# A change to a kernel

A Trainium2 kernel in raw Bass. Each change is traced through the code before it is run; then its result is given, and at the end why.

## The inputs

From the reference program:

~~~python
D_MODEL = 1024
BATCH = 1
SEQ = 1024
DEPTH = 1
MIX_WIDTH = D_MODEL
GDN_WIDTH = MIX_WIDTH // 2
GDN_HEAD_DIM = 64
GDN_HEADS = GDN_WIDTH // GDN_HEAD_DIM
GDN_CHUNK = 64
CONV_K = 5
SGU_WIDTH = MIX_WIDTH - GDN_WIDTH
SGU_GROUPS = 4
SGU_GROUP_DIM = SGU_WIDTH // SGU_GROUPS
SGU_CHUNK = 128
FF_DIM = 4 * D_MODEL
EPS = 1e-6
SPLIT_SIZES = (GDN_WIDTH, GDN_WIDTH, GDN_WIDTH, GDN_WIDTH,
               GDN_HEADS, GDN_HEADS, GDN_HEADS, GDN_HEADS,
               SGU_WIDTH, SGU_WIDTH)
SPLIT_POINTS = tuple(int(s) for s in np.cumsum(SPLIT_SIZES)[:-1])
IN_COLS = sum(SPLIT_SIZES)
_first_inputs = first_inputs
_narrow_inputs = first_inputs
CHUNK = 64
SSM_WIDTH = D_MODEL // 2
SSM_GROUP = 16
SSM_GROUPS = SSM_WIDTH // SSM_GROUP
SSM_STATE = 64
CONV_WIDTH = D_MODEL // 2
CONV_K_2 = 3
FFN_HIDDEN = ((8 * D_MODEL // 3 + 255) // 256) * 256
IN_COLS_2 = SSM_WIDTH + 3 * CONV_WIDTH + 2 * D_MODEL
ALPHA = (2.0 * DEPTH) ** 0.25
BETA = (8.0 * DEPTH) ** -0.25
def setup_inputs(seed=0):
    out = dict(first_inputs(seed))
    for name, value in second_inputs(seed + 1).items():
        if name != "x":
            out[name + "_2"] = value
    return out
def setup_inputs(seed=0):
    import zlib
    import numpy as np
    out = dict(_drawn_inputs(seed))
    spreads = {}
    factors = {'glu_b_2': 2.921}
    for name, (base, spread) in spreads.items():
        noise = np.random.default_rng([zlib.crc32(name.encode()), seed]).standard_normal(out[name].shape)
        drawn = base * np.exp(spread * noise) if base else spread * noise
        out[name] = __import__('jax').numpy.asarray(drawn.astype(out[name].dtype))
    for name, factor in factors.items():
        out[name] = (out[name] * factor).astype(out[name].dtype)
    return out
~~~

## The kernel

This version passes the check below. Parts that the changes do not touch are left out, as marked.

~~~python
from contextlib import ExitStack
import numpy as np
import concourse.bass as bass
from concourse import mybir
F32 = mybir.dt.float32
F32R = mybir.dt.float32r
ALU = mybir.AluOpType
ACT = mybir.ActivationFunctionType
AX_X = mybir.AxisListType.X
P = 128
SEQ = 1024
D = 1024
NT = SEQ // P
KT = D // P
BANKS = 8
HEADS, HD = 8, 64
GW = HEADS * HD
CONV_K = 5
SG = 4
FF = 4096
EPS = 1e-6
LN_EPS = 1e-5
ALPHA = 2.0 ** 0.25
W2 = 512
WT = W2 // P
SSM_C = 16
SSM_G = W2 // SSM_C
SSM_P = 64
SUB = 8
GE = 4
SSM_ROUNDS = SSM_G // GE
# ... lines 32 to 77 left out
G_NORM2 = G_WOUT + 16
G_FF = G_NORM2 + 16
FF_ROUND = 24
FF_ROUNDS = FF // 512
# ... lines 82 to 92 stand in the diff
G_LN1 = G_WO + 16
G_F2 = G_LN1 + 16
F2_ROUND = 24
def build(nc, A, out, consts):
    with ExitStack() as ctx:
        def sem(name):
            return ctx.enter_context(nc.semaphore(name))
        WORDS = 52736
        arena = (nc.sbuf_base + 31) // 32 * 32
        sb = ctx.enter_context(nc.sbuf_tensor("sb", [P, WORDS], F32))
        ps = ctx.enter_context(nc.psum_tensor("ps", [P, BANKS, 512], F32))
        def area(at, *shape, parts=P):
            size = int(np.prod(shape))
            assert at + size <= WORDS
            v = sb[0:parts, at:at + size]
            if len(shape) == 2:
                v = v.rearrange("p (a b) -> p a b", b=shape[1])
            elif len(shape) == 3:
                v = v.rearrange("p (a b c) -> p a b c", b=shape[1], c=shape[2])
            return v
# ... lines 113 to 118 left out
        AT_X, AT_H, AT_W, AT_WORK, AT_CONST = 0, 8192, 16384, 24576, 46336
        X = area(AT_X, NT, D)
        H = area(AT_H, KT, SEQ)
        ring = [area(AT_W, 8, 512), area(AT_W + 4096, 8, 512)]
# ... lines 123 to 125 left out
        at = AT_CONST + MASKS * P
# ... lines 127 to 145 left out
        SU = area(AT_X + 4096, NT, GW)
        SV = area(AT_WORK + 12288, NT, GW)
        O = SV
# ... lines 149 to 171 left out
        S = [area(TMP + 4096 + 256 * d, 4, HD) for d in range(2)]
# ... lines 173 to 194 left out
        fft = [plain_area(f"fft{b}", AT_WORK + 20480 + 512 * b, 512) for b in range(2)]
        xn = area(AT_WORK + 8192, NT, D)
        BZ = area(AT_WORK, WT, SEQ)
        U = area(AT_WORK + 4096, NT, W2)
        YA = area(AT_WORK + 4096, WT, SEQ)
# ... lines 200 to 206 stand in the diff
        hids = [split_area(f"hid_{n}", AT_WORK + 2048 * q, 2, SEQ) for q, n in enumerate(("hi", "lo"))]
        ws2 = [[split_area(f"v{b}_{n}", AT_WORK + 4096 + 4096 * b + 2048 * q, 2048) for q, n in enumerate(("hi", "lo"))]
               for b in range(3)]
        wraw2 = [plain_area(f"vraw{b}", AT_WORK + 16384 + 2048 * b, 2048) for b in range(3)]
        hg = [plain_area(f"hg{b}", AT_WORK + 16384 + 6144 + 512 * b, 512) for b in range(2)]
        assert AT_WORK + 16384 + 6144 + 1024 <= AT_CONST + 2 * LEVELS * P
        at2 = AT_CONST
        bias_col = area(at2, 28)
# ... lines 215 to 220 stand in the diff
        (s_lr, s_li, s_dt, s_x, s_k, s_r, s_e, s_mag, s_th, s_sin, s_cos, s_half, s_den, s_nr, s_fr, s_fi,
         s_phi, s_r8, s_t1, s_t2) = (small(n) for n in range(20))
        at2 += 640
        pw_re = area(at2, 9, SSM_G, parts=SSM_P)
# ... lines 225 to 234 left out
        v_re, v_im = (area(sm + 1024 + 576 * n, GE, 9 * SSM_C, parts=SSM_P) for n in range(2))
        kall = area(sm + 2176, GE, P, parts=SSM_C)
        toep = area(sm + 2688, GE, P)
        wl_re, wl_im = (area(sm + 3200 + 256 * n, GE, SSM_P) for n in range(2))
        e_re, e_im = (area(sm + 3712 + 512 * n, GE, P, parts=SSM_P) for n in range(2))
        r8 = area(sm + 4736, GE, P, parts=SSM_P)
        d_re, d_im = (area(sm + 5248 + 512 * n, GE, P, parts=SSM_P) for n in range(2))
        uT = area(sm + 6272, GE, P)
# ... lines 243 to 247 left out
        yt = area(T2 + 1152, GE, P)
        b2_in = sem("b2_in")
# ... lines 250 to 252 left out
        ssm_own = sem("ssm_own")
        ssm_pre = sem("ssm_pre")
        ssm_w = sem("ssm_w")
        ssm_k = sem("ssm_k")
        ssm_u = sem("ssm_u")
        ssm_angle = sem("ssm_angle")
# ... lines 259 to 266 stand in the diff
        ln_sum = sem("ln_sum")
        ln_mean = sem("ln_mean")
        ln_sq = sem("ln_sq")
        ln_scaled = sem("ln_scaled")
# ... lines 271 to 275 left out
        full = [sem(f"full{b}") for b in range(BANKS)]
        drained = [sem(f"drained{b}") for b in range(BANKS)]
        consts_in = sem("consts_in")
        x_in = sem("x_in")
        slab_in = [sem(f"slab_in{b}") for b in range(2)]
# ... lines 281 to 326 left out
        def where(start, k, i=None, per=0):
            g = start + k
            use = g // BANKS
            return g % BANKS, (use if i is None else i * (per // BANKS) + use)
        def wait_full(eng, start, k, i=None, per=0):
            b, use = where(start, k, i, per)
            eng.wait_ge(full[b], use + 1)
            return b
        def wait_drained(eng, start, k, i=None, per=0):
            b, use = where(start, k, i, per)
            eng.wait_ge(drained[b], use + 1)
        def wait_bank(eng, start, k, i=None, per=0):
            b, use = where(start, k, i, per)
            if i is not None or use > 0:
                eng.wait_ge(drained[b], use)
            return b
# ... lines 343 to 351 left out
        def at_round(start, i, per):
            return (start + i * per, {}) if isinstance(i, int) else (start, dict(i=i, per=per))
        def rounds(eng, count, body):
            with eng.Fori(0, count - 1) as i:
                body(i, False)
            body(count - 1, True)
# ... lines 358 to 372 left out
        def _(sp):
# ... lines 374 to 388 left out
            for n, c0 in enumerate(slab_cols):
                if n >= 2:
                    wait_full(sp, *slab_last[n - 2])
                sp.dma_start(ring[n % 2], w_in[:, c0:c0 + 512].rearrange("(k p) n -> p k n", p=P)
                             ).then_inc(slab_in[n % 2], 16)
# ... lines 394 to 399 left out
            for h in range(2):
                sp.dma_start(ring[h], w_out[:, 512 * h:512 * h + 512].rearrange("(k p) n -> p k n", p=P)
                             ).then_inc(slab_in[h], 16)
# ... lines 403 to 430 left out
            last_ff = G_FF + (FF_ROUNDS - 1) * FF_ROUND
            wi2 = A["w_in_2"].rearrange("(k p) n -> p k n", p=P)
            wait_full(sp, last_ff, 7)
            sp.dma_start(ring[0], wi2[:, :, 0:512]).then_inc(slab_in[0], 16)
# ... lines 435 to 441 stand in the diff
            sp.dma_start(s_x, A["log_dt"].partition_broadcast(SSM_P)).then_inc(ssm_in, 16)
            for dst, name in ((b_re, "b_re"), (b_im, "b_im"), (c_re, "c_re"), (c_im, "c_im")):
                sp.dma_start(dst, A[name]).then_inc(ssm_in, 16)
            sp.dma_start(iota, A["counts"].partition_broadcast(SSM_P)).then_inc(ssm_in, 16)
            sp.dma_start(d_row, A["ssm_d"].partition_broadcast(P)).then_inc(ssm_in, 16)
            sp.dma_start(u_row, A["b_in"].rearrange("(a n) -> a n", a=1)[0, 0:W2].partition_broadcast(P)).then_inc(ssm_in, 16)
# ... lines 448 to 464 stand in the diff
                wait_full(sp, G_MRG - MRG_ROUND, 13, i, MRG_ROUND)
                sp.dma_start(ring[1][:, :, 0:256], wi2[:, :, bass.ds(i * 256 + 2048, 256)]).then_inc(slab_in[1], 16)
                sp.dma_start(ring[1][:, :, 256:512], wi2[:, :, bass.ds(i * 256 + 3072, 256)]).then_inc(slab_in[1], 16)
                wait_full(sp, G_MRG - MRG_ROUND, 15, i, MRG_ROUND)
                sp.dma_start(ring[0][:, 0:4, 0:256].rearrange("p k (n c) -> p k n c", c=4), wsv[:, :, bass.ds(i * 64, 64), :]).then_inc(slab_in[0], 16)
                sp.dma_start(ring[0][:, 0:4, 256:512].rearrange("p k (n c) -> p k n c", c=4), wcv[:, :, bass.ds(i * 64, 64), :]).then_inc(slab_in[0], 16)
# ... lines 471 to 473 left out
            sp.dma_start(ring[1], wov[:, :, 0:512]).then_inc(slab_in[1], 16)
            wait_full(sp, last_mrg, 15)
            sp.dma_start(ring[0], wov[:, :, 512:1024]).then_inc(slab_in[0], 16)
# ... lines 477 to 508 left out
        def _(pe):
            def turn(dst, src):
                return nc.tensor.transpose(dst, src, ident)
            def rows_to_features(start, src):
                for j in range(NT):
                    pe.wait_ge(norm_rows, norm_base[0] + j + 1)
                    for h in range(2):
# ... lines 516 to 519 left out
                        mm.then_inc(full[b], 1)
# ... lines 521 to 528 left out
            def feature_tile(slot, ft, start, k0, kts=KT, src=H):
                for h in range(2):
                    b = wait_bank(pe, start, k0 + h)
                    for k in range(kts):
                        mm = nc.tensor.matmul(ps[:, b, :], ring[slot][:, k, ft * P:(ft + 1) * P],
                                              src[:, k, h * 512:h * 512 + 512], start=(k == 0), stop=(k == kts - 1))
                    mm.then_inc(full[b], 1)
# ... lines 536 to 581 left out
            with pe.Fori(0, NT) as i:
                both, batches = range(2), [(d, h) for d in range(2) for h in range(2)]
                def bank(*key):
                    return wait_bank(pe, G_GDN, GDN_AT[key], i, GDN_ROUND)
                def ready(*key):
                    wait_drained(pe, G_GDN, GDN_AT[key], i, GDN_ROUND)
# ... lines 588 to 650 left out
                for d, h in batches:
# ... lines 652 to 660 left out
                    mm.then_inc(full[b], 1)
                for d in both:
# ... lines 663 to 667 left out
                    mm.then_inc(full[b], 1)
            for t in range(NT):
# ... lines 670 to 673 left out
                mm.then_inc(full[b], 1)
            for t in range(NT):
                wait_drained(pe, G_MIXT, t)
            for n in range(2):
                pe.wait_ge(slab_in[n], 16 * 4)
# ... lines 679 to 688 left out
            def ff_round(i, last):
                start, at = at_round(G_FF, i, FF_ROUND)
                for ft in range(4):
                    if ft % 2 == 0:
                        pe.wait_ge(w_lo, i * 4 + ft // 2 + 1)
                    wv = [w.ap().rearrange("p (k n) -> p k n", n=256) for w in ws[ft // 2]]
                    for h in range(2):
                        b = wait_bank(pe, start, 2 * ft + h, **at)
                        cols = slice((ft % 2) * P, (ft % 2) * P + P)
                        split_product(ps[:, b, :], lambda a, k: wv[a][:, k, cols],
                                      lambda a, k: Hs[a][:, k, h * 512:h * 512 + 512], KT).then_inc(full[b], 1)
                for k in range(8):
                    wait_drained(pe, start, k, **at)
                for h in range(2):
                    pe.wait_ge(w_lo, i * 4 + 2 + h + 1)
                    wv = [w.ap().rearrange("p (k n) -> p k n", n=512) for w in ws[h]]
                    for t in range(NT):
                        b = wait_bank(pe, start, 8 + 8 * h + t, **at)
                        split_product(ps[:, b, :], lambda a, k: ffs[a][:, k, t * P:(t + 1) * P],
                                      lambda a, k: wv[a][:, k, :], 4).then_inc(full[b], 1)
# ... lines 709 to 712 left out
            def product(start, k0, out_ap, terms, i=None, per=0):
                b = wait_bank(pe, start, k0, i, per)
                for n, (lhs, rhs) in enumerate(terms):
                    mm = nc.tensor.matmul(out_ap(b), lhs, rhs, start=(n == 0), stop=(n == len(terms) - 1))
                mm.then_inc(full[b], 1)
# ... lines 718 to 783 stand in the diff
                        k0 = 4 * (2 * ft + h)
                        ca = slice(ft * P, ft * P + P)
                        cb = slice(256 + ft * P, 256 + ft * P + P)
                        for n, (slot, cols, src, kts) in enumerate(((1, ca, H, 8), (1, cb, H, 8),
                                                                    (0, ca, YA, 4), (0, cb, BZ, 4))):
                            product(G_MRG, k0 + n, lambda b: ps[:, b, :],
                                    [(ring[slot][:, k, cols], src[:, k, hc]) for k in range(kts)], i, MRG_ROUND)
            for k in range(3, 16, 4):
# ... lines 792 to 798 stand in the diff
                    pe.wait_ge(ln_rows, j + 1)
                    for h in range(2):
                        b = wait_bank(pe, start, 2 * j + h)
# ... lines 802 to 804 left out
                        mm.then_inc(full[b], 1)
# ... lines 806 to 808 left out
            def f2_round(i, last):
                start, at = at_round(G_F2, i, F2_ROUND)
                for ft in range(2):
                    pe.wait_ge(v_lo, i * 3 + ft + 1)
                    wv = [w.ap().rearrange("p (k n) -> p k n", n=256) for w in ws2[ft]]
                    for h in range(2):
                        for n in range(2):
                            b = wait_bank(pe, start, 4 * ft + 2 * h + n, **at)
                            split_product(ps[:, b, :], lambda a, k: wv[a][:, k, P * n:P * n + P],
                                          lambda a, k: Hs[a][:, k, 512 * h:512 * h + 512], KT).then_inc(full[b], 1)
# ... lines 819 to 822 left out
                for t in range(NT):
                    for h in range(2):
                        b = wait_bank(pe, start, 8 + 2 * t + h, **at)
                        split_product(ps[:, b, :], lambda a, k: hids[a][:, k, t * P:(t + 1) * P],
                                      lambda a, k: wv[a][:, k, 512 * h:512 * h + 512], 2).then_inc(full[b], 1)
            rounds(pe, F2_ROUNDS, f2_round)
        @block.scalar
        def _(act):
            steps = [0]
            def then(ins):
                ins.then_inc(act_step, 1)
                steps[0] += 1
                act.wait_ge(act_step, steps[0])
# ... lines 836 to 891 left out
            with act.Fori(0, NT) as i:
# ... lines 893 to 895 left out
                def drain(key, dst):
                    b = arrived(*key)
                    nc.scalar.copy(dst, ps[:, b, 0:dst.shape[1] * dst.shape[2]]
                                   .rearrange("p (k c) -> p k c", c=dst.shape[2])).then_inc(drained[b], 1)
# ... lines 900 to 914 left out
                for name, dst in (("keys", KTr), ("queries", QTr)):
                    for d in both:
                        drain((name, d), dst[d])
# ... lines 918 to 921 left out
                for d, h in batches:
                    drain(("U", 0, d, h), batch(Um[d], h))
                for lv in range(1, LEVELS):
                    for name, dst in (("Q", Qt), ("U", Um)):
                        for d, h in batches:
                            drain((name, lv, d, h), batch(dst[d], h))
                for d, h in batches:
                    drain(("u", d, h), batch(un[d], h))
# ... lines 930 to 949 left out
            def round_slab(q, i):
                act.wait_ge(raw_in[q % 2], i * 32 + 16 * (q // 2 + 1))
                ff_slab_done(act, q - 2, i)
                nc.scalar.copy(ws[q % 2][0].ap(), wraw[q % 2]).then_inc(w_hi, 1)
# ... lines 954 to 979 left out
            square_sums(X, after_ff, junk=area(AT_H, NT, D))
            root(NT)
            copy_features(G_NORM3, strided)
# ... lines 983 to 1006 stand in the diff
                                     ACT.Gelu_apprx_tanh).then_inc(drained[b], 1)
            for k in range(8):
                b = wait_full(act, G_GLU, k)
                if k >= 4:
                    wait_drained(act, G_GLU, k - 4)
                nc.scalar.activation(sig[k % 4], ps[:, b, :], ACT.Sigmoid, bias=glu_col[:, k // 2:k // 2 + 1]
                                     ).then_inc(sig_done, 1)
            with act.Fori(0, MRG_ROUNDS) as i:
                wait_drained(act, G_MRG - MRG_ROUND, 13, i, MRG_ROUND)
                nc.scalar.copy(bias_now[:, 0, :], bias_col[:, bass.ds(i * 2 + 12, 2)])
                nc.scalar.copy(bias_now[:, 1, :], bias_col[:, bass.ds(i * 2 + 20, 2)]).then_inc(bias_set, 1)
                act.wait_ge(bias_set, i + 1)
                for ft in range(2):
                    for h in range(2):
# ... lines 1021 to 1023 left out
                        for n in range(2):
                            b = wait_full(act, G_MRG, k0 + n, i, MRG_ROUND)
                            nc.scalar.activation(sig[2 * (r % 2) + n], ps[:, b, :], ACT.Sigmoid,
                                                 bias=bias_now[:, n, ft:ft + 1]
# ... lines 1028 to 1051 left out
            def round_slab2(q, i, waited=True):
                act.wait_ge(raw2_in[q], i * (32 if q < 2 else 16) + (32 if q < 2 else 16))
                nc.scalar.copy(ws2[q][0].ap(), wraw2[q]).then_inc(v_hi, 1)
            for q in range(3):
                round_slab2(q, 0)
            def f2_round(i, last):
                start, at = at_round(G_F2, i, F2_ROUND)
                for q in range(4):
# ... lines 1060 to 1066 left out
                    nc.scalar.copy(hids[0][:, q // 2, 512 * (q % 2):512 * (q % 2) + 512], hg[q % 2]).then_inc(hid_hi, 1)
# ... lines 1068 to 1079 left out
        def _(dve):
            V = nc.vector
            steps = [0]
            def then(ins):
                ins.then_inc(dve_step, 1)
                steps[0] += 1
                dve.wait_ge(dve_step, steps[0])
# ... lines 1087 to 1112 left out
            for ct in range(12):
# ... lines 1114 to 1119 left out
                for k in range(1, CONV_K):
                    ins = V.scalar_tensor_tensor(c, r[:, k:k + SEQ], conv_taps[:, ct, k:k + 1], c, ALU.mult, ALU.add)
# ... lines 1122 to 1129 left out
            for t in range(NT):
# ... lines 1131 to 1133 left out
                ins = V.tensor_scalar(rs_arg[:, 16 * t:16 * t + 16], vst[:, 0:16], EPS, None, ALU.add)
# ... lines 1135 to 1166 left out
            for t in range(NT):
                wait_drained(dve, G_ROWS, 16 + t)
                ins = group_sums(t, SV[:, t, :], P, SG, sq4)
# ... lines 1170 to 1175 left out
            for t in range(NT):
# ... lines 1177 to 1183 left out
                ins = group_sums(t, SU[:, t, :], P, SG, sq4)
# ... lines 1185 to 1193 left out
            ins = V.memset(S[1].rearrange("p a b -> p (a b)"), 0.0)
            ins.then_inc(gdn_ready, 1)
            dve.wait_ge(gdn_ready, 1)
            with dve.Fori(0, NT) as i:
                own = [0]
# ... lines 1199 to 1201 left out
                def chain(ins):
                    ins.then_inc(gdn_step, 1)
                    own[0] += 1
                    dve.wait_ge(gdn_step, i * GDN_OWN + own[0])
                def arrived(*key):
                    return wait_full(dve, G_GDN, GDN_AT[key], i, GDN_ROUND)
                def ready(*key):
                    wait_drained(dve, G_GDN, GDN_AT[key], i, GDN_ROUND)
# ... lines 1210 to 1258 left out
                def between(lv):
# ... lines 1260 to 1276 left out
                    if lv == 4:
                        for d in both:
                            for x in range(2):
                                lo = HD * x
                                ins = V.tensor_copy(egl[d][lo:lo + HD, :], ex[d][lo:lo + HD, 1, :]
# ... lines 1282 to 1316 left out
            for t in range(NT):
                ins = group_sums(t, O[:, t, :], HD, HEADS, sq8)
# ... lines 1319 to 1409 left out
            reduce_angle(s_th, s_x, s_k).then_inc(ssm_angle, 1)
# ... lines 1411 to 1460 left out
            V.memset(toep.rearrange("p a b -> p (a b)"), 0.0).then_inc(toep_in, 16)
            then(V.memset(not_first.rearrange("p a b -> p (a b)"), 1.0))
            then(V.memset(not_first[:, :, 0], 0.0))
            then(V.memset(d_re[:, :, 0], 0.0))
            then(V.memset(d_im[:, :, 0], 0.0))
            for j in range(NT):
                b = wait_full(dve, G_U, j)
# ... lines 1468 to 1477 stand in the diff
                    dve.wait_ge(ssm_own, i * SSM_OWN + own[0])
                def complex_product(out_re, out_im, a, b, t, conj=False, last_im=None):
                    (ar, ai), (br, bi) = a, b
                    chain(V.tensor_tensor(t[0], ar, br, mul))
                    chain(V.tensor_tensor(t[1], ai, bi, mul))
                    chain(V.tensor_tensor(out_re, t[0], t[1], add if conj else sub))
# ... lines 1484 to 1490 stand in the diff
                    return groups(x).unsqueeze(3).broadcast_to([SSM_P, GE, n, SSM_C])
                def chans(x, n):
                    return x[:, gs, :].unsqueeze(2).broadcast_to([SSM_P, GE, n, SSM_C])
# ... lines 1494 to 1501 left out
                chain(V.tensor_scalar(k, x, 1.0 / TWO_PI, ROUNDER, mul, add))
                chain(V.tensor_scalar(k, k, ROUNDER, None, sub))
                chain(V.scalar_tensor_tensor(x, k, -TWO_PI_HI, x, mul, add))
# ... lines 1505 to 1517 stand in the diff
                chain(complex_product(split(v_re), split(v_im), (chans(c_re, 9), chans(c_im, 9)),
                                      (lags(pw_re, 9), lags(pw_im, 9)), t))
                chain(V.tensor_scalar(v_im, v_im, -1.0, None, mul))
                for n, x in enumerate((bb_re, bb_im)):
                    chain(V.tensor_scalar(bst[:, n, 0:GE * SSM_C].rearrange("p (g c) -> p g c", c=SSM_C), x[:, gs, :],
                                          1.0, None, mul))
# ... lines 1524 to 1533 stand in the diff
                dr, di = d_re[:, :, 1:P], d_im[:, :, 1:P]
# ... lines 1535 to 1589 stand in the diff
                if k == 0:
# ... lines 1591 to 1596 stand in the diff
            V.memset(s_t2, 0.0).then_inc(merged_rows, 8)
            with dve.Fori(0, MRG_ROUNDS) as i:
                for ft in range(2):
                    for h in range(2):
# ... lines 1601 to 1603 left out
                        for n, x in enumerate((s0, s1)):
                            wait_drained(dve, G_MRG, k0 + n, i, MRG_ROUND)
                            b = wait_full(dve, G_MRG, k0 + 2 + n, i, MRG_ROUND)
                            V.tensor_tensor(x, x, ps[:, b, :], mul).then_inc(drained[b], 1)
                        for n in range(2):
                            wait_drained(dve, G_MRG, k0 + 2 + n, i, MRG_ROUND)
# ... lines 1610 to 1631 left out
            for j in range(NT):
                wait_full(dve, G_LN1, 2 * j + 1)
                ins = V.tensor_scalar(X[:, j, :], X[:, j, :], ALPHA, None, mul)
# ... lines 1635 to 1640 left out
            def f2_round(i, last):
# ... lines 1642 to 1657 left out
                if not last:
                    rest_slab2(2, i + 1)
            rounds(dve, F2_ROUNDS, f2_round)
            for k in range(8, 24):
# ... lines 1662 to 1668 stand in the diff
    import concourse.bacc as _bacc
    from concourse import mybir as _mybir
    from concourse.bass_utils import run_bass_kernel_spmd as _run
# ... lines 1672 to 1698 left out
    A = {n: nc.dram_tensor(f"in_{n}", a.shape, _mybir.dt.from_np(a.dtype), kind="ExternalInput").ap()
# ... lines 1700 to 1704 left out
~~~

## The check

Each version is built for the chip and then run in the instruction-level simulator with its race detector on. The run must end, and the outputs must be finite and agree with the reference within bounds. A version can fail by a data race, a semaphore race, a deadlock, NaN or inf, wrong values, a read of memory that it has not written, or a refusal by the build. The simulator fills memory that was never written with NaN and refuses most reads of bytes that still belong to an earlier tile. The race detector takes semaphore waits and drains, with what follows from them, as order. Queue order serves between TensorE's matmuls and transposes, except in the row-tile case below; on another engine it does not order a compute instruction's write after an earlier compute instruction's read, whatever the distance. It also counts as data races, when nothing orders them, two engines on one PSUM bank and 32-partition quadrant, reads included; two matmuls from different row tiles of one tiling mode into one bank and quadrant; and two Pool instructions in which different Q7 cores both read or both write the same 16 partitions, the cores being counted from each operand's start partition. A wait on an engine's compute instruction covers its earlier compute instructions. Most reads of SBUF or PSUM bytes last written under another tensor's name are refused, padding included.

## Change 1, to the kernel above

~~~diff
--- before.py
+++ after.py
@@ -82,11 +82,13 @@
 G_NORM3 = G_FF + FF_ROUNDS * FF_ROUND
 G_U = G_NORM3 + 16
 G_SSM = G_U + 8
-SSM_ROUND = 8
-G_HCB = G_SSM + SSM_ROUNDS * SSM_ROUND
-G_YT = G_HCB + 24
+SSM_STEP = 12
+SSM_ROUND = 2 * SSM_STEP
+S_HC, S_WT, S_KALL, S_UT, S_W, S_Y = 0, 2, 4, 5, 6, 8
+G_YT = G_SSM + SSM_ROUNDS * SSM_STEP
 G_GLU = G_YT + 8
-G_MRG = G_GLU + 8
+G_B = G_GLU + 8
+G_MRG = G_B + 8
 MRG_ROUND = 16
 MRG_ROUNDS = 4
 G_WO = G_MRG + MRG_ROUNDS * MRG_ROUND
@@ -200,7 +202,10 @@
         M = area(AT_WORK + 8192, KT, SEQ)
         gT = area(AT_WORK + 8192, WT, SEQ)
         T2 = AT_WORK + 16384
-        zp = [area(T2 + 1280 * b, 10 * P) for b in range(2)]
+        hc_slab = [area(AT_W + 1024 * b, KT, P) for b in range(2)]
+        zp = area(AT_W + 2048, WT, 10 * P)
+        h_now = area(AT_W + 7168, SEQ)
+        b_slab = area(AT_WORK + 12288, KT, W2)
         d_row = area(T2 + 2560, W2)
         u_row = area(T2 + 3072, W2)
         sig = [area(T2 + 512 * b, 512) for b in range(4)]
@@ -215,6 +220,7 @@
         glu_col = area(at2 + 28, WT)
         taps2 = area(at2 + 32, WT, 3)
         bias_now = area(at2 + 44, 2, 2)
+        hc_bias = area(at2 + 48, 2)
         at2 += 64
         def small(n):
             return area(at2 + 32 * n, SSM_G, parts=SSM_P)
@@ -259,8 +265,9 @@
         ssm_trig = sem("ssm_trig")
         ssm_state = sem("ssm_state")
         toep_in = sem("toep_in")
-        cgate = sem("cgate")
-        z_own = sem("z_own")
+        hc_in = [sem(f"hc_in{b}") for b in range(2)]
+        hc_bias_set = sem("hc_bias_set")
+        conv2_done = sem("conv2_done")
         sig_done = sem("sig_done")
         mrg_own = sem("mrg_own")
         f2_gate = sem("f2_gate")
@@ -435,7 +442,6 @@
             sp.dma_start(bias_col, A["bias_col"]).then_inc(b2_in, 16)
             sp.dma_start(glu_col, A["glu_col"]).then_inc(b2_in, 16)
             sp.dma_start(taps2, A["conv_taps_2"].rearrange("p (t k) -> p t k", k=3)).then_inc(b2_in, 16)
-            sp.dma_start(ring[1], wi2[:, :, 512:1024]).then_inc(slab_in[1], 16)
             wait_full(sp, last_ff, 23)
             sp.dma_start(s_lr, A["lam_re"]).then_inc(ssm_in, 16)
             sp.dma_start(s_li, A["lam_im"]).then_inc(ssm_in, 16)
@@ -448,17 +454,27 @@
             sp.wait_ge(norm_rows, 24)
             sp.dma_start(gain, A["ln1_g"].partition_broadcast(P)).then_inc(gain_in, 16)
             sp.dma_start(shift, A["ln1_b"].partition_broadcast(P)).then_inc(gain_in, 16)
-            with sp.Fori(0, SSM_ROUNDS) as i:
-                wait_drained(sp, G_SSM, 2, i, SSM_ROUND)
-                for lag in range(SUB):
-                    rows = slice(SSM_C * lag, SSM_C * (lag + 1))
-                    sp.dma_start(toep[rows, :, SSM_C * lag:P], kall[:, :, 0:P - SSM_C * lag]).then_inc(toep_in, 16)
             wait_full(sp, G_U, 7)
-            sp.dma_start(ring[0], wi2[:, :, 1024:1536]).then_inc(slab_in[0], 16)
-            wait_full(sp, G_HCB, 7)
-            sp.dma_start(ring[1], wi2[:, :, 1536:2048]).then_inc(slab_in[1], 16)
-            wait_full(sp, G_HCB, 15)
+            for r in range(2):
+                sp.dma_start(hc_slab[r], wi2[:, :, 512 * (r + 1):512 * (r + 1) + P]).then_inc(hc_in[r], 16)
+            def ssm_moves(i, last):
+                for r in range(2):
+                    start, at = at_round(G_SSM + SSM_STEP * r, i, SSM_ROUND)
+                    wait_full(sp, start, S_HC + 1, **at)
+                    if not last:
+                        sp.dma_start(hc_slab[r], wi2[:, :, bass.ds(i * P + (512 * (r + 1) + P), P)]
+                                     ).then_inc(hc_in[r], 16)
+                    wait_drained(sp, start, S_KALL, **at)
+                    for lag in range(SUB):
+                        rows = slice(SSM_C * lag, SSM_C * (lag + 1))
+                        sp.dma_start(toep[rows, :, SSM_C * lag:P], kall[:, :, 0:P - SSM_C * lag]).then_inc(toep_in, 16)
+            rounds(sp, SSM_ROUNDS // 2, ssm_moves)
+            last_ssm = G_YT - SSM_STEP
             sp.dma_start(ring[0][:, 0:4, :], A["glu_w"].rearrange("(k p) n -> p k n", p=P)).then_inc(slab_in[0], 16)
+            for g in range(GE):
+                wait_drained(sp, last_ssm, S_Y + g)
+            sp.dma_start(b_slab, wi2[:, :, 1536:2048]).then_inc(slab_in[1], 16)
+            sp.wait_ge(conv2_done, 1)
             wsv = A["w_ssm_out"].rearrange("(k p) (n c) -> p k n c", p=P, c=4)
             wcv = A["w_conv_out"].rearrange("(k p) (n c) -> p k n c", p=P, c=4)
             with sp.Fori(0, MRG_ROUNDS) as i:
@@ -718,66 +734,81 @@
             pe.wait_ge(slab_in[0], 16 * 5)
             row_tiles(0, G_U, 0)
             pe.wait_ge(ssm_pre, 1)
-            with pe.Fori(0, SSM_ROUNDS) as i:
+            def ssm_step(i, r):
                 def bank(k):
-                    return wait_bank(pe, G_SSM, k, i, SSM_ROUND)
-                pe.wait_ge(ssm_w, i + 1)
+                    return wait_bank(pe, G_SSM, SSM_STEP * r + k, i, SSM_ROUND)
+                def ready(k):
+                    wait_drained(pe, G_SSM, SSM_STEP * r + k, i, SSM_ROUND)
+                pe.wait_ge(hc_in[r], i * 16 + 16)
+                for h in range(2):
+                    b = bank(S_HC + h)
+                    for k in range(KT):
+                        mm = nc.tensor.matmul(ps[:, b, :], hc_slab[r][:, k, :], H[:, k, h * 512:h * 512 + 512],
+                                              start=(k == 0), stop=(k == KT - 1))
+                    mm.then_inc(full[b], 1)
+                pe.wait_ge(ssm_w, i * 2 + r + 1)
                 for n, src in enumerate((wt_re, wt_im)):
-                    b = bank(n)
+                    b = bank(S_WT + n)
                     for g in range(GE):
                         mm = nc.tensor.matmul(ps[:, b, g * SSM_P:(g + 1) * SSM_P], src[:, g, :],
                                               ident[0:SSM_P, 0:SSM_P], start=True, stop=True)
                     mm.then_inc(full[b], 1)
-                b = bank(2)
+                b = bank(S_KALL)
                 for g in range(GE):
                     nc.tensor.matmul(ps[:, b, g * P:(g + 1) * P], bst[:, 0, SSM_C * g:SSM_C * g + P], v_re[:, g, 0:P],
                                      start=True, stop=False)
                     mm = nc.tensor.matmul(ps[:, b, g * P:(g + 1) * P], bst[:, 1, SSM_C * g:SSM_C * g + P], v_im[:, g, 0:P],
                                           start=False, stop=True)
                 mm.then_inc(full[b], 1)
-                pe.wait_ge(ssm_u, i + 1)
-                b = bank(3)
+                pe.wait_ge(ssm_u, i * 2 + r + 1)
+                b = bank(S_UT)
                 for g in range(GE):
                     mm = turn(ps[:, b, g * P:(g + 1) * P], Uq[:, g, :])
                 mm.then_inc(full[b], 1)
                 for n, wl in enumerate((wl_re, wl_im)):
-                    wait_drained(pe, G_SSM, n, i, SSM_ROUND)
-                    wait_drained(pe, G_SSM, 3, i, SSM_ROUND)
-                    b = bank(4 + n)
+                    ready(S_WT + n)
+                    ready(S_UT)
+                    b = bank(S_W + n)
                     for g in range(GE):
                         mm = nc.tensor.matmul(ps[0:SSM_P, b, g * P:(g + 1) * P], wl[:, g, :], uT[:, g, :],
                                               start=True, stop=True)
                     mm.then_inc(full[b], 1)
-                pe.wait_ge(toep_in, i * 16 * SUB + 16 * SUB + 16)
-                pe.wait_ge(ssm_state, i + 1)
-                for n in range(2):
-                    b = bank(6 + n)
-                    for q in range(2):
-                        g = 2 * n + q
-                        o = ps[:, b, q * P:(q + 1) * P]
-                        nc.tensor.matmul(o, uT[:, g, :], toep[:, g, :], start=True, stop=False)
-                        nc.tensor.matmul(o, d_re[:, g, :], v_re[:, g, SSM_C:SSM_C + P], start=False, stop=False)
-                        mm = nc.tensor.matmul(o, d_im[:, g, :], v_im[:, g, SSM_C:SSM_C + P], start=False, stop=True)
+                pe.wait_ge(toep_in, i * (32 * SUB) + (16 * SUB * (r + 1) + 16))
+                pe.wait_ge(ssm_state, i * 2 + r + 1)
+                for g in range(GE):
+                    b = bank(S_Y + g)
+                    o = ps[:, b, 0:P]
+                    nc.tensor.matmul(o, uT[:, g, :], toep[:, g, :], start=True, stop=False)
+                    nc.tensor.matmul(o, d_re[:, g, :], v_re[:, g, SSM_C:SSM_C + P], start=False, stop=False)
+                    mm = nc.tensor.matmul(o, d_im[:, g, :], v_im[:, g, SSM_C:SSM_C + P], start=False, stop=True)
                     mm.then_inc(full[b], 1)
-            for n, slot in enumerate((1, 0, 1)):
-                pe.wait_ge(slab_in[slot], 16 * (5 + (n + 1) // 2))
-                for ft in range(4):
-                    feature_tile(slot, ft, G_HCB, 8 * n + 2 * ft)
+            with pe.Fori(0, SSM_ROUNDS // 2) as i:
+                for r in range(2):
+                    ssm_step(i, r)
+            for g in range(GE):
+                wait_drained(pe, G_YT - SSM_STEP, S_Y + g)
             for j in range(NT):
                 b = wait_bank(pe, G_YT, j)
                 for q in range(4):
                     mm = turn(ps[:, b, q * P:(q + 1) * P], U[:, j, q * P:(q + 1) * P])
                 mm.then_inc(full[b], 1)
-            pe.wait_ge(slab_in[0], 16 * 7)
+            pe.wait_ge(slab_in[0], 16 * 6)
             for j in range(NT):
                 wait_drained(pe, G_YT, j)
             for ft in range(4):
                 feature_tile(0, ft, G_GLU, 2 * ft, kts=4, src=gT)
+            pe.wait_ge(slab_in[1], 16 * 5)
+            for ft in range(WT):
+                for h in range(2):
+                    product(G_B, 2 * ft + h, lambda b: ps[:, b, :],
+                            [(b_slab[:, k, ft * P:ft * P + P], H[:, k, h * 512:h * 512 + 512]) for k in range(KT)])
             for k in range(8):
                 wait_drained(pe, G_GLU, k)
+            for k in range(8):
+                wait_drained(pe, G_B, k)
             with pe.Fori(0, MRG_ROUNDS) as i:
-                pe.wait_ge(slab_in[1], i * 32 + 16 * 8)
-                pe.wait_ge(slab_in[0], i * 32 + 16 * 9)
+                pe.wait_ge(slab_in[1], i * 32 + 16 * 7)
+                pe.wait_ge(slab_in[0], i * 32 + 16 * 8)
                 for ft in range(2):
                     for h in range(2):
                         hc = slice(512 * h, 512 * h + 512)
@@ -792,7 +823,7 @@
                 wait_drained(pe, last_mrg, k)
             pe.wait_ge(merged_rows, 8 + 4 * MRG_ROUNDS)
             for n, slot in enumerate((1, 0)):
-                pe.wait_ge(slab_in[slot], 16 * (15 if slot == 1 else 16))
+                pe.wait_ge(slab_in[slot], 16 * (14 if slot == 1 else 15))
                 row_tiles(slot, G_WO, 8 * n, src=M)
             def ln_rows_to_features(start):
                 for j in range(NT):
@@ -983,24 +1014,34 @@
             act.wait_ge(ssm_angle, 1)
             nc.scalar.activation(s_sin, s_th, ACT.Sin)
             nc.scalar.activation(s_half, s_th, ACT.Sin, scale=0.5).then_inc(ssm_sin, 1)
-            with act.Fori(0, SSM_ROUNDS) as i:
+            act.wait_ge(b2_in, 48)
+            def ssm_step(i, r):
+                n = i * 2 + r
                 def drain(k, dst, parts, width):
-                    b = wait_full(act, G_SSM, k, i, SSM_ROUND)
+                    b = wait_full(act, G_SSM, SSM_STEP * r + k, i, SSM_ROUND)
                     nc.scalar.copy(dst, ps[0:parts, b, 0:GE * width].rearrange("p (k c) -> p k c", c=width)
                                    ).then_inc(drained[b], 1)
-                act.wait_ge(ssm_angle, i + 2)
+                act.wait_ge(ssm_angle, n + 2)
                 nc.scalar.activation(e_im, tt4[0], ACT.Sin)
                 nc.scalar.activation(e_re, tt4[0], ACT.Sin, scale=0.5).then_inc(ssm_trig, 1)
-                drain(0, wl_re, P, SSM_P)
-                drain(1, wl_im, P, SSM_P)
-                act.wait_ge(toep_in, i * 16 * SUB + 16)
-                drain(2, kall, SSM_C, P)
-                drain(3, uT, P, P)
-            act.wait_ge(b2_in, 48)
-            for k in range(8):
-                b = wait_full(act, G_HCB, k)
-                nc.scalar.activation(BZ[:, k // 2, 512 * (k % 2):512 * (k % 2) + 512], ps[:, b, :], ACT.Identity,
-                                     bias=bias_col[:, k // 2:k // 2 + 1]).then_inc(drained[b], 1)
+                if r == 0:
+                    for h in range(2):
+                        b = wait_full(act, G_SSM, S_HC + h, i, SSM_ROUND)
+                        nc.scalar.activation(h_now[:, 512 * h:512 * h + 512], ps[:, b, :], ACT.Identity,
+                                             bias=hc_bias[:, 0:1]).then_inc(drained[b], 1)
+                drain(S_WT, wl_re, P, SSM_P)
+                drain(S_WT + 1, wl_im, P, SSM_P)
+                act.wait_ge(toep_in, i * (32 * SUB) + (16 * SUB * r + 16))
+                drain(S_KALL, kall, SSM_C, P)
+                drain(S_UT, uT, P, P)
+            with act.Fori(0, SSM_ROUNDS // 2) as i:
+                for h in range(2):
+                    wait_drained(act, G_SSM - SSM_STEP, S_HC + h, i, SSM_ROUND)
+                nc.scalar.copy(hc_bias[:, 0:1], bias_col[:, bass.ds(i, 1)])
+                nc.scalar.copy(hc_bias[:, 1:2], bias_col[:, bass.ds(i + 4, 1)]).then_inc(hc_bias_set, 1)
+                act.wait_ge(hc_bias_set, i + 1)
+                for r in range(2):
+                    ssm_step(i, r)
             for j in range(NT):
                 b = wait_full(act, G_YT, j)
                 nc.scalar.activation(gT[:, :, j * P:(j + 1) * P], ps[:, b, :].rearrange("p (k c) -> p k c", c=P),
@@ -1468,10 +1509,12 @@
                 V.tensor_tensor(U[:, j, :], ps[:, b, :], u_row, add).then_inc(drained[b], 1)
             for j in range(NT):
                 wait_drained(dve, G_U, j)
+            V.memset(zp[:, :, 0:2 * P], 0.0)
             V.memset(s_t1, 0.0).then_inc(ssm_pre, 1)
             dve.wait_ge(ssm_pre, 1)
-            with dve.Fori(0, SSM_ROUNDS) as i:
-                own = [0]
+            dve.wait_ge(b2_in, 48)
+            def ssm_step(i, r, own):
+                n0 = i * 2 + r
                 def chain(ins):
                     ins.then_inc(ssm_own, 1)
                     own[0] += 1
@@ -1484,7 +1527,7 @@
                     chain(V.tensor_tensor(t[0], ar, bi, mul))
                     chain(V.tensor_tensor(t[1], ai, br, mul))
                     return V.tensor_tensor(out_im, t[0], t[1], sub if conj else add)
-                gs = bass.ds(i * GE, GE)
+                gs = bass.ds(n0 * GE, GE)
                 def groups(x):
                     return x[:, :, gs].rearrange("p j g -> p g j")
                 def lags(x, n):
@@ -1505,13 +1548,13 @@
                 chain(V.scalar_tensor_tensor(x, k, -TWO_PI_LO, x, mul, add))
                 V.tensor_scalar(x, x, PI_IN, -PI_IN, ALU.min, ALU.max).then_inc(ssm_angle, 1)
                 V.tensor_tensor(r8, s_r8[:, gs].unsqueeze(2).broadcast_to([SSM_P, GE, P]), not_first, mul)
-                Uv = U[:, :, bass.ds(i * (GE * SSM_C), GE * SSM_C)].rearrange("p j (g c) -> p g j c", c=SSM_C)
+                Uv = U[:, :, bass.ds(n0 * (GE * SSM_C), GE * SSM_C)].rearrange("p j (g c) -> p g j c", c=SSM_C)
                 Uqv = Uq.rearrange("p g (j c) -> p g j c", c=SSM_C)
                 for g in range(GE):
                     ins = V.tensor_scalar(Uqv[:, g, :, :], Uv[:, g, :, :], 1.0, None, mul)
                 ins.then_inc(ssm_u, 1)
-                dve.wait_ge(ssm_u, i + 1)
-                dve.wait_ge(ssm_trig, i + 1)
+                dve.wait_ge(ssm_u, n0 + 1)
+                dve.wait_ge(ssm_trig, n0 + 1)
                 chain(V.tensor_tensor(e_re, e_re, e_re, mul))
                 chain(V.tensor_scalar(e_re, e_re, -2.0, 1.0, mul, add))
                 t = scratch(9)
@@ -1524,10 +1567,18 @@
                 t = scratch(8)
                 complex_product(split(wt_re), split(wt_im), (chans(bb_re, 8), chans(bb_im, 8)),
                                 (lags(rv_re, 8), lags(rv_im, 8)), t).then_inc(ssm_w, 1)
-                dve.wait_ge(ssm_w, i + 1)
+                dve.wait_ge(ssm_w, n0 + 1)
+                if r == 1:
+                    dve.wait_ge(hc_bias_set, i + 1)
+                    for h in range(2):
+                        wait_drained(dve, G_SSM, S_HC + h, i, SSM_ROUND)
+                        b = wait_full(dve, G_SSM, SSM_STEP + S_HC + h, i, SSM_ROUND)
+                        V.scalar_tensor_tensor(zp[:, bass.ds(i, 1), 2 * P + 512 * h:2 * P + 512 * h + 512]
+                                               .rearrange("p a b -> p (a b)"), ps[:, b, :], hc_bias[:, 1:2],
+                                               h_now[:, 512 * h:512 * h + 512], add, mul).then_inc(drained[b], 1)
                 w = []
                 for n in range(2):
-                    b = wait_full(dve, G_SSM, 4 + n, i, SSM_ROUND)
+                    b = wait_full(dve, G_SSM, SSM_STEP * r + S_W + n, i, SSM_ROUND)
                     w.append(ps[0:SSM_P, b, :].rearrange("p (g c) -> p g c", c=P)[:, :, 0:P - 1])
                 er, ei = e_re[:, :, 1:P], e_im[:, :, 1:P]
                 t = [tt4[0][:, :, 1:P], tt4[1][:, :, 1:P]]
@@ -1535,55 +1586,45 @@
                 chain(V.tensor_tensor(t[0], er, w[0], mul))
                 chain(V.tensor_tensor(t[1], ei, w[1], mul))
                 chain(V.tensor_tensor(dr, t[0], t[1], add))
-                b1 = where(G_SSM, 5)[0]
-                b0 = where(G_SSM, 4)[0]
+                b1 = where(G_SSM, SSM_STEP * r + S_W + 1)[0]
+                b0 = where(G_SSM, SSM_STEP * r + S_W)[0]
                 V.tensor_tensor(t[0], er, w[1], mul).then_inc(drained[b1], 1)
                 V.tensor_tensor(t[1], ei, w[0], mul).then_inc(drained[b0], 1)
-                wait_drained(dve, G_SSM, 5, i, SSM_ROUND)
-                wait_drained(dve, G_SSM, 4, i, SSM_ROUND)
+                wait_drained(dve, G_SSM, SSM_STEP * r + S_W + 1, i, SSM_ROUND)
+                wait_drained(dve, G_SSM, SSM_STEP * r + S_W, i, SSM_ROUND)
                 chain(V.tensor_tensor(di, t[0], t[1], sub))
                 def flat(x):
                     return x.rearrange("p a b -> p (a b)")
                 chain(V.tensor_tensor_scan(flat(s_re), flat(r8), flat(d_re), 0.0, mul, add))
                 chain(V.tensor_tensor_scan(flat(s_im), flat(r8), flat(d_im), 0.0, mul, add))
                 complex_product(d_re, d_im, (e_re, e_im), (s_re, s_im), tt4).then_inc(ssm_state, 1)
-                dve.wait_ge(ssm_state, i + 1)
-                dv = d_row[:, bass.ds(i * (GE * SSM_C), GE * SSM_C)].rearrange("p (g c) -> p g c", c=SSM_C)
+                dve.wait_ge(ssm_state, n0 + 1)
+                dv = d_row[:, bass.ds(n0 * (GE * SSM_C), GE * SSM_C)].rearrange("p (g c) -> p g c", c=SSM_C)
                 ytv = yt.rearrange("p g (j c) -> p g j c", c=SSM_C)
                 chain(V.tensor_tensor(ytv, Uqv, dv.unsqueeze(2).broadcast_to([P, GE, SUB, SSM_C]), mul))
-                for n in range(2):
-                    b = wait_full(dve, G_SSM, 6 + n, i, SSM_ROUND)
-                    chain(V.tensor_tensor(yt[:, 2 * n:2 * n + 2, :], yt[:, 2 * n:2 * n + 2, :],
-                                          ps[:, b, 0:2 * P].rearrange("p (g c) -> p g c", c=P), add))
-                    for g in range(2 * n, 2 * n + 2):
-                        ins = V.tensor_scalar(Uv[:, g, :, :], ytv[:, g, :, :], 1.0, None, mul)
-                    ins.then_inc(drained[b], 1)
-                    wait_drained(dve, G_SSM, 6 + n, i, SSM_ROUND)
+                for g in range(GE):
+                    b = wait_full(dve, G_SSM, SSM_STEP * r + S_Y + g, i, SSM_ROUND)
+                    chain(V.tensor_tensor(yt[:, g, :], yt[:, g, :], ps[:, b, 0:P], add))
+                    V.tensor_scalar(Uv[:, g, :, :], ytv[:, g, :, :], 1.0, None, mul).then_inc(drained[b], 1)
+                for g in range(GE):
+                    wait_drained(dve, G_SSM, SSM_STEP * r + S_Y + g, i, SSM_ROUND)
+            with dve.Fori(0, SSM_ROUNDS // 2) as i:
+                own = [0]
+                for r in range(2):
+                    ssm_step(i, r, own)
                 assert own[0] == SSM_OWN, own[0]
-            dve.wait_ge(b2_in, 48)
-            for b in range(2):
-                then(V.memset(zp[b], 0.0))
             for ft in range(WT):
-                z = zp[ft % 2]
-                for h in range(2):
-                    k = 2 * ft + h
-                    wait_drained(dve, G_HCB, k)
-                    b = wait_full(dve, G_HCB, 8 + k)
-                    V.scalar_tensor_tensor(z[:, 2 * P + 512 * h:2 * P + 512 * h + 512], ps[:, b, :],
-                                           bias_col[:, 4 + ft:5 + ft], BZ[:, ft, 512 * h:512 * h + 512],
-                                           add, mul).then_inc(drained[b], 1)
-                    wait_drained(dve, G_HCB, 8 + k)
+                z = zp[:, ft, :]
                 then(V.tensor_copy(z[:, 1:P], z[:, 8 * P:9 * P - 1]))
                 then(V.tensor_copy(z[:, P + 1:2 * P], z[:, 9 * P:10 * P - 1]))
                 o = BZ[:, ft, :]
                 then(V.tensor_scalar(o, z[:, 0:SEQ], taps2[:, ft, 0:1], None, mul))
                 then(V.scalar_tensor_tensor(o, z[:, P:P + SEQ], taps2[:, ft, 1:2], o, mul, add))
-                then(V.scalar_tensor_tensor(o, z[:, 2 * P:2 * P + SEQ], taps2[:, ft, 2:3], o, mul, add))
-            for k in range(8):
-                b = wait_full(dve, G_HCB, 16 + k)
-                o = BZ[:, k // 2, 512 * (k % 2):512 * (k % 2) + 512]
-                V.scalar_tensor_tensor(o, ps[:, b, :], bias_col[:, 8 + k // 2:9 + k // 2], o, add, mul
-                                       ).then_inc(drained[b], 1)
+                ins = V.scalar_tensor_tensor(o, z[:, 2 * P:2 * P + SEQ], taps2[:, ft, 2:3], o, mul, add)
+                if ft < WT - 1:
+                    then(ins)
+            ins.then_inc(conv2_done, 1)
+            dve.wait_ge(conv2_done, 1)
             for k in range(8):
                 dve.wait_ge(sig_done, k + 1)
                 hs = slice(512 * (k % 2), 512 * (k % 2) + 512)
@@ -1591,6 +1632,11 @@
                     wait_full(dve, G_YT, 7)
                 b = where(G_GLU, k)[0]
                 V.tensor_tensor(YA[:, k // 2, hs], gT[:, k // 2, hs], sig[k % 4], mul).then_inc(drained[b], 1)
+            for k in range(8):
+                b = wait_full(dve, G_B, k)
+                o = BZ[:, k // 2, 512 * (k % 2):512 * (k % 2) + 512]
+                V.scalar_tensor_tensor(o, ps[:, b, :], bias_col[:, 8 + k // 2:9 + k // 2], o, add, mul
+                                       ).then_inc(drained[b], 1)
             then(V.memset(s_t1, 0.0))
             for k in range(8):
                 wait_drained(dve, G_GLU, k)
@@ -1662,7 +1708,7 @@
                 wait_drained(dve, last_f2, k)
             layer_rows(2)
 GDN_OWN = 14
-SSM_OWN = 35
+SSM_OWN = 74
 PI_IN = 3.1415925
 def kernel(**inputs):
     import numpy as _np
~~~

### Trace

1. Hunks in order.
- Bank plan: `SSM_STEP = 12`, `SSM_ROUND = 24`; G_HCB goes, G_B comes, and all later starts shift.
- Areas: `hc_slab`, `zp` and `h_now` go into the AT_W ring, and `b_slab` to AT_WORK+12288. `hc_bias` is two words at at2+48.
- Semaphores: `cgate` and `z_own` go; `hc_in[2]`, `hc_bias_set` and `conv2_done` come.
- SP: slab loads move into `ssm_moves`; then glu_w, `b_slab` and a `conv2_done` wait.
- PE: `ssm_step(i, r)` with HC matmuls and one bank per Y group, G_B products, and new slab_in counts.
- Act: HC drain for r=0 and bias copies. DVE: zp product for r=1, per-group Y drains, conv, and a G_B loop. `SSM_OWN` becomes 74.

2. Addresses. The ring is 16384..24576. `hc_slab` takes 16384..17408 and 17408..18432, `zp` (4*1280) takes 18432..23552, and `h_now` takes 23552..24576. They are disjoint and fill the ring. `hc_bias` at 48..50 sits behind `bias_now` (44..48), inside the 64 words.

3. Do the first writes hit live ring data? SP loads both slabs after `wait_full(sp, G_U, 7)`, so the U matmuls on ring[0] are complete. DVE clears `zp[:, :, 0:2 * P]` after draining all of G_U, which follows every PE instruction of the FF phase. The old code loaded ring[1] before `wait_full(sp, last_ff, 23)`, so that half was free by then.

4. Banks, relative to G_SSM (a multiple of 8, if G_FF is; that base lies in left-out lines).
- r=0: HC 0,1; WT 2,3; KALL 4; UT 5; W 6,7; Y (8..11) on 0..3.
- r=1 (12..23): HC 4,5; WT 6,7; KALL 0; UT 1; W 2,3; Y 4..7.
- The next trip, 24.., starts at bank 0 again. Each i adds 24/8 = 3 uses, as `i * (per // BANKS)` counts.
- Every index is issued once. Drains: Act takes HC r=0, WT, KALL and UT; DVE takes HC r=1, W and Y. That is one increment per use.

5. Can bank waits close a cycle? At r=1, HC needs KALL and UT of r=0, which Act drains. WT needs W of r=0, and KALL, UT and W need Y of r=0, which DVE drains before starting r=1. Y on banks 4,5 needs HC r=1, which DVE drains before it asks for W. At i=1, HC on banks 0,1 needs KALL and UT of r=1. WT needs W, and KALL/UT/W need Y 20..23. No cycle appears.

6. Act's top wait is `wait_drained(act, G_SSM - SSM_STEP, S_HC + h, i, SSM_ROUND)`. With G = G_SSM/8, i=0 asks banks 4,5 for G-1, already reached. i=1 asks for G+2, which is index 12/13 of trip 0, the DVE product. So `hc_bias` column 1 and `h_now` are rewritten only after DVE has read them. Column 0 is read by Act's own activations. Is its rewrite ordered? DVE waited for the HC r=0 drains before that product, so yes, through DVE.

7. `hc_in[r]`: PE wants 16(i+1). SP reloads after full HC+1 of the same (i, r), so one load is in flight at a time, and no later increment can meet the wait. The load in body i starts at column `i * P + (512*(r+1) + P)`, tile i+1. i=0..2 loads tiles 1..3, and body(3, True) loads none.

8. `toep_in`: 16 from the memset and 128 per step. Act wants 16, 144, then 272 before writing kall. PE wants 144, 272, ..., 1040 at i=3, r=1; the total is 16+8*128 = 1040. The next toep DMAs wait for KALL drained. That follows the previous Y matmuls because matmuls complete in program order, as the Trainium skill's TensorE page states, and full comes from the later one.

9. Own counts. The old step had 35 chains with two on yt; now there are four, so 37, twice is 74. `own` is created once per trip and `i * SSM_OWN + own[0]` uses the same base. ssm_w, ssm_u, ssm_trig and ssm_state use 2i+r+1, and ssm_angle n+2 with one increment before the loop. All agree.

10. The DVE product. In0 is PSUM, in1 is SBUF, and the scalar is `hc_bias[:, 1:2]`, so there is one tensor input from PSUM. (ps + bias) * h is the old formula. Tile i uses bias columns i and i+4, weight columns 512+128i and 1024+128i, and zp row i: the old values. Is merging a size-one axis in `.rearrange("p a b -> p (a b)")` on a dynamic slice legal? The merge changes no address; no line printed refuses it, but the builder's code is not visible.

11. Conv. z[0] and z[P] are zero from the memset, 1:P and P+1:2P are copied, and 2P..10P were written by four trips of two halves. So `z[:, 0:SEQ]` reads only written words. Later DVE semaphore waits cover the zp writes. BZ is wholly written by the first tap; the final tap raises conv2_done and DVE waits.

12. glu_w into `ring[0][:, 0:4, :]` covers 16384..18432, exactly the hc slabs. SP has passed the last HC full for both r, and kall's DMAs do not touch it. zp above it is safe while conv runs.

13. `b_slab` covers AT_WORK+12288..16384, ending at T2. It replaces SSM scratch. SP waits for the last Y drained on all four groups, which follows all PE reads of uT, d and toep and the DVE reads of them. gT ends at 12288, so there is no overlap. M overlaps it, but DVE writes M after consuming all of G_B's fulls. The exact place of `sm` is left out, but any SSM scratch there is finished by then.

14. slab_in. Slot 0: 5 before, glu 6, MRG 8+2i, last 6+8+1 = 15. Slot 1: 4 before, b_slab 5, MRG 7+2i, last 5+8+1 = 14. All match. Could MRG loads meet the wait for 80? SP first waits `G_MRG - 16 + 13` = G_B+5 full, issued after that wait. Ring[1] loads also sit behind conv2_done, and ring[0] loads behind G_B+7, after GLU.

15. Tail. PE waits for the last Y drains before transposing U, replacing order once given by G_HCB. YA overwrites U only after `wait_full(dve, G_YT, 7)`. sig now shares T2 with SSM scratch, no longer with `zp`: Act's first sigmoid follows G_GLU full, which follows those Y drains. MRG's sigmoids follow PE's drained waits on G_GLU and G_B. The DVE GLU loop needs no G_B, and Act's MRG wait at i=0 is G_B+5, drained by DVE: no cycle.

16. `cgate` and `z_own` appear in no removed use. Whether left-out lines name them cannot be seen. Semaphores rise by two.

17. Weighing: no fault was found. The riskiest new access is the hc_bias/h_now handoff across trips, closed by Act's `wait_drained` at G_SSM - SSM_STEP. What remains is builder acceptance of the sliced zp view and unseen names. The forecast is a pass.

Verdict before the run: it passes the check (chance of passing: 84 in 100).

### Result

The version passed the check.

## Why change 1 passed

A near version failed with a data race:

~~~text
RaceCondition: Single-core race (core 0)
READ(sb) without proper synchronization with prior op WRITE(sb) which is DVE instruction #2132, but this READ is only synchronized with DVE instructions through #2129.
Prior Instruction I-8156 : DVE TensorScalarPtr wait:S[ssm_own]>=R[DVE_tmp_8153] out=[dt.float32@sb_set:R[DVE_tmp_7921][[52736, 128], [512, 8], [1, 16]]] in=[dt.float32@sb_set+42112:[[52736, 128], [1, 128]], 1] op0=AluOpType.mult reverse0=False op1=AluOpType.bypass reverse1=False apply_transpose=False is_tensor_scalar_addr=False is_scalar_tensor_tensor=False is_tensor_tensor_scan=False negate_second_output=False  update:S[drained5]++1
[cut]
~~~

From that version to this one:

~~~diff
--- before.py
+++ after.py
@@ -786,4 +786,6 @@
                 for r in range(2):
                     ssm_step(i, r)
+            for g in range(GE):
+                wait_drained(pe, G_YT - SSM_STEP, S_Y + g)
             for j in range(NT):
                 b = wait_bank(pe, G_YT, j)
~~~

The riskiest place is the handoff from the last SSM step to the `G_YT` transposes. Each Y copy in DVE writes 16 columns in all eight rows of U (`Uv[:, g, :, :]`, the message's `[512, 8], [1, 16]`), while `turn(..., U[:, j, q * P:(q + 1) * P])` reads every column of row j. The old kernel had the `G_HCB` products between them; their bank waits covered the Y drains.

With those removed, `wait_bank(pe, G_YT, j)` gives too little. `G_YT` follows 96 indices, so j = 0 lands on the bank of `G_SSM` itself, last used by `S_KALL` of r = 1 and drained by Act. The last step's Y groups sit four to seven banks further on, modulo 8.

The near version lacked the loop `wait_drained(pe, G_YT - SSM_STEP, S_Y + g)`. Its message names a DVE write that updates `drained5`. The write reads sb+42112, the start of `yt` (T2 + 1152), so it is the copy of Y group 0. The READ is synchronized only through #2129, three short of #2132: between the `ssm_state` increment and this copy the code has exactly the `yt` product and the group's add. The reader is cut off in the message, but the repair adds waits to PE alone, directly before its transposes of U. The added loop waits for all four groups and closes it.

The deciding rule comes from the message: a read on another engine needs a wait that covers the write. On the chip, the Trainium skill's architecture page says that engines order each other only through semaphores. No chip run was made.

The trace in hindsight. The forecast was right. Step 15 decided it: PE "waits for the last Y drains before transposing U, replacing order once given by G_HCB". Steps 4 and 13 supply the banks and the lifetimes around it. Recounting gives the same numbers: `SSM_OWN` 2 * 37 = 74, toep_in 1040, slab_in 14 and 15, and the act wait of step 6 reaching index 12/13 of trip 0. One premise does not hold: steps 4 and 6 take `G_SSM` as a multiple of 8 (step 4 with an "if"). Y group 0 of r = 1 is index 20 and updates `drained5`, so `G_SSM` is 1 modulo 8. Every bank number in steps 4 to 6 is then one higher, modulo 8, and `G_SSM/8` is not a whole number. The pairs of indices that share a bank stay the same, so the conclusions stand. The pass settles the builder's acceptance of the sliced `zp` view (step 10) and the unseen uses of `cgate` and `z_own` (step 16). Step 13's place of `sm` rested on left-out lines.

To carry over. When a change removes a phase between a producer and a consumer on different engines, list the bank waits that phase carried. Check that the consumer now waits for every write it reads, since its own bank wait may cover a different product.
